# A change to a kernel

A Trainium2 kernel in Tile. Each change is traced through the code before it is run; then its result is given, and at the end why.

## The inputs

From the reference program:

~~~python
D_MODEL = 1024
BATCH = 1
SEQ = 1024
DEPTH = 2
DEC_BATCH = 1
DEC_SEQ = 1024
PAST_LEN = 128
GRID_W = 64
D_MIX = D_MODEL
D_POOL = D_MODEL // 4
POOL_GROUPS = 4
POOL_GW = D_POOL // POOL_GROUPS
POOL_WINDOWS = (2, 4, 8, 16)
HEAD_DIM = 64
N_Q_HEADS = (D_MODEL // 2) // HEAD_DIM
N_KV_HEADS = 2
GQA_GROUP = N_Q_HEADS // N_KV_HEADS
D_ATTN = N_Q_HEADS * HEAD_DIM
D_KV = N_KV_HEADS * HEAD_DIM
D_RG = D_MODEL // 4
RG_BLOCKS = 4
RG_BW = D_RG // RG_BLOCKS
CONV_W = 4
RG_C = 8.0
ROPE_THETA = 10000.0
Q_BLOCK = 128
EPS = 1e-6
D_IN = D_POOL + D_ATTN + 2 * D_KV + D_RG + D_MIX
kernel_name = "hymba_pool_gqa_rglru_encoder"
_drawn_inputs = setup_inputs
def setup_inputs(seed: int = 0) -> dict:
    key = jax.random.key(seed)
    ks = jax.random.split(key, 24)
    f32 = jnp.float32
    nrm = lambda k, shape, s: jax.random.normal(k, shape, f32) * s
    u_lam = jax.random.uniform(ks[20], (DEPTH, 2, D_RG), f32, 0.9, 0.999)
    s_lam = u_lam ** (1.0 / RG_C)
    return {
        "x_prompt": nrm(ks[0], (BATCH, SEQ, D_MODEL), 1.0),
        "x_sample": nrm(ks[1], (DEC_BATCH, DEC_SEQ, D_MODEL), 1.0),
        "c_prompt": nrm(ks[2], (BATCH, D_MODEL), 1.0),
        "c_sample": nrm(ks[3], (DEC_BATCH, D_MODEL), 1.0),
        "ada_w": nrm(ks[4], (DEPTH, D_MODEL, 3 * D_MODEL), 0.5 * D_MODEL ** -0.5),
        "ada_b": nrm(ks[5], (DEPTH, 3 * D_MODEL), 0.02),
        "norm_pre": 1.0 + nrm(ks[6], (DEPTH, D_MODEL), 0.05),
        "norm_post": 1.0 + nrm(ks[7], (DEPTH, D_MODEL), 0.05),
        "w_in": nrm(ks[8], (DEPTH, D_MODEL, D_IN), D_MODEL ** -0.5),
        "w_out": nrm(ks[9], (DEPTH, D_MIX, D_MODEL), D_MIX ** -0.5),
        "pool_w": nrm(ks[10], (DEPTH, POOL_GROUPS, POOL_GW, POOL_GW), POOL_GW ** -0.5),
        "pool_scale": 1.0 + nrm(ks[11], (DEPTH, D_POOL), 0.1),
        "q_norm": 1.0 + nrm(ks[12], (DEPTH, HEAD_DIM), 0.05),
        "k_norm": 1.0 + nrm(ks[13], (DEPTH, HEAD_DIM), 0.05),
        "conv_w": nrm(ks[14], (DEPTH, CONV_W, D_RG), CONV_W ** -0.5),
        "conv_b": nrm(ks[15], (DEPTH, D_RG), 0.02),
        "rg_wa": nrm(ks[16], (DEPTH, 2, RG_BLOCKS, RG_BW, RG_BW), RG_BW ** -0.5),
        "rg_ba": nrm(ks[17], (DEPTH, 2, D_RG), 0.02),
        "rg_wx": nrm(ks[18], (DEPTH, 2, RG_BLOCKS, RG_BW, RG_BW), RG_BW ** -0.5),
        "rg_bx": nrm(ks[19], (DEPTH, 2, D_RG), 0.02),
        "rg_lambda": jnp.log(s_lam) - jnp.log1p(-s_lam),
    }
def setup_inputs(seed=0):
    import zlib
    import numpy as np
    out = dict(_drawn_inputs(seed))
    spreads = {}
    factors = {'pool_scale': 4.587,
     'q_norm': 8.0,
     'k_norm': 8.0,
     'rg_ba': 64.0,
     'rg_bx': 33.183,
     'conv_b': 3.135}
    for name, (base, spread) in spreads.items():
        noise = np.random.default_rng([zlib.crc32(name.encode()), seed]).standard_normal(out[name].shape)
        drawn = base * np.exp(spread * noise) if base else spread * noise
        out[name] = __import__('jax').numpy.asarray(drawn.astype(out[name].dtype))
    for name, factor in factors.items():
        out[name] = (out[name] * factor).astype(out[name].dtype)
    return out
~~~

## The kernel

This version passes the check below. Parts that the changes do not touch are left out, as marked.

~~~python
from bisect import insort
from contextlib import ExitStack
import concourse.bass as bass
import concourse.tile as tile
from concourse import mybir
from concourse._compat import with_exitstack
from concourse.masks import make_identity
F32 = mybir.dt.float32
F32R = mybir.dt.float32r
F16 = mybir.dt.float16
I32 = mybir.dt.int32
AF = mybir.ActivationFunctionType
ALU = mybir.AluOpType
AX = mybir.AxisListType
P = 128
D = 1024
T = 1024
NK = D // P
HD = 64
EPS = 1e-6
DEPTH = 2
C_POOL, C_Q, C_K, C_V, C_RG, C_GATE = 0, 256, 768, 896, 1024, 1280
PSHIFT = 9.704060527839234
R_ADAB, R_NPRE, R_NPOST, R_PSC, R_CW, R_CB, R_BA, R_BX, R_LAM = 0, 24, 32, 40, 42, 50, 52, 56, 60
TUNE = [
# ... lines 26 to 44 stand in the diff
LAYER = [
    dict(fly=5, keep=2, wfly=1, wfrom=(0, 0), wrank=95.9, ada=-9.6, akeep=4),
    dict(fly=4, keep=3, wfly=1, wfrom=(1, 0), wrank=136.8, ada=81.4, akeep=7),
]
LAT = {
    "P": dict(P=0.0, A=0.197, D=0.196, G=0.2, S=0.2), "A": dict(P=0.06, A=0.14, D=0.14, G=0.06, S=0.14),
    "D": dict(P=0.2, A=0.17, D=0.13, G=0.155, S=0.15), "G": dict(P=0.13, A=0.075, D=0.06, G=0.06, S=0.1),
    "X": dict.fromkeys("PADGS", 0.1),
}
PARTS = {}
# ... lines 55 to 60 stand in the diff
class Order:
    def __init__(self, pools):
        self.now = 0.0
        self.free_at = dict.fromkeys("PADGSX", 0.0)
        self.ready, self.last, self.home = {}, {}, {}
# ... lines 66 to 71 stand in the diff
    def spawn(self, rank, gen):
        self.live.append([rank, gen, None])
    def eligible(self, n):
        if n is None:
            return 0.0
        eng, on, bufs, keep, cond = n
        if cond is not None and not cond():
            return None
# ... lines 80 to 85 stand in the diff
            if k and p not in self.avail and self.claims[p] < k:
                return None
            if k:
                t = max(t, a[k - 1])
        if "|" in eng:
            t = max(t, min(self.free_at[e] - self.tune[e] for e in eng.split("|")))
        else:
# ... lines 93 to 100 stand in the diff
        while self.live:
            best = None
            for z in self.live:
                t = self.eligible(z[2])
                if t is None:
                    continue
                key = (max(t, self.now), z[0])
                if best is None or key < best[0]:
                    best = (key, z)
            if best is None and not self.tight:
                self.tight = True
                continue
            if best is None:
                raise RuntimeError(f"no stream can go on at {self.now}: {[(z[0], z[1].__name__, z[2][2:4], z[2][4] and z[2][4]()) for z in self.live]}"
                    f" {({p: len(a) for p, a in self.avail.items()}, self.claims, sorted(self.home))}")
            self.tight = False
            (self.now, _), z = best
            try:
                z[2] = next(z[1])
            except StopIteration:
                self.live.remove(z)
# ... lines 122 to 130 stand in the diff
        if port:
            t = self.port(e, t, dur)
            self.held.append((t, t + dur, e))
            if len(self.held) > 80:
# ... lines 135 to 144 stand in the diff
            u = max((b for a, b, w in self.held if w != e and a < t + dur - 0.05 and b > t + 0.02), default=None)
            if u is None:
                return t
            t = u
    def clock(self, t):
# ... lines 150 to 154 left out
    def dma(self, dur, outs, ins, hold, tail, e="S"):
        t = max(self.now, self.free_at[e], self.lanes[self.issued % 8])
        for ap in ins:
            t = max(t, self.there(ap.name, "S"))
        for ap in outs:
            t = max(t, self.last.get(ap.name, 0.0))
        x = max(t + 1.3, self.free_at["X"])
        self.free_at["X"] = x + dur
        self.free_at[e] = max(t + hold, x + dur - (1.8 if hold > 1.0 else 9.0))
        t = x + dur + tail
        self.lanes[self.issued % 8] = t
        self.issued += 1
        for ap in (*ins, *outs):
            self.last[ap.name] = max(self.last.get(ap.name, 0.0), t)
        for ap in outs:
            self.ready.setdefault(ap.name, {})["X"] = t
    def mark(self, name, *tiles):
        self.ready[name] = {}
        for x in tiles:
            for w, t in self.ready[key(x)].items():
                self.ready[name][w] = max(self.ready[name].get(w, 0.0), t)
        return Mark(name)
    def claim(self, name, n, sticky=False):
        self.claims[name] = self.claims.get(name, 0) + n
        if sticky:
            self.sticky.add(name)
    def unclaim(self, name):
        self.claims.pop(name)
    def take(self, pool, tile):
        self.avail.get(pool, self.avail["s"]).pop(0)
        self.home[tile.name] = pool
        if pool not in self.avail:
            self.claims[pool] -= 1
            assert self.claims[pool] >= 0, pool
# ... lines 189 to 194 stand in the diff
                self.claims[pool] += 1
def need(eng="", on=(), cond=None, keep=0, **bufs):
    return eng, on, bufs, keep, cond
def cols(ap):
    n = 1
    for x in ap.shape[1:]:
        n *= x
    return n
@with_exitstack
def tile_hymba_encoder(
    ctx: ExitStack,
    tc: tile.TileContext,
    x_prompt: bass.AP,
    x_sample: bass.AP,
    c_prompt: bass.AP,
    c_sample: bass.AP,
    ada_w: bass.AP,
    ada_b: bass.AP,
    norm_pre: bass.AP,
    norm_post: bass.AP,
    w_in: bass.AP,
    w_out: bass.AP,
    pool_w: bass.AP,
    pool_scale: bass.AP,
    q_norm: bass.AP,
    k_norm: bass.AP,
    conv_w: bass.AP,
    conv_b: bass.AP,
    rg_wa: bass.AP,
    rg_ba: bass.AP,
    rg_wx: bass.AP,
    rg_bx: bass.AP,
    rg_lambda: bass.AP,
    rope_cos: bass.AP,
    rope_sin: bass.AP,
    edge_rcnt: bass.AP,
    y_prompt: bass.AP,
    y_sample: bass.AP,
    nsl: int = 2 * DEPTH,
# ... lines 234 to 250 stand in the diff
        uid[0] += 1
        return f"{s}_{uid[0]}"
    def slot(shape, dt, name, pool="s"):
        return od.take(pool, sp.tile(shape, dt, tag="s", name=nm(name)))
    def half(shape, dt, name):
        return od.take("h", hp_.tile(shape, dt, tag="h", name=nm(name)))
# ... lines 257 to 267 stand in the diff
        if rhs.dtype == F32:
            d = max(4 * n * 0.000417, 0.214) if out.shape[0] == P else 0.26
        else:
            d = {128: 0.0025 + n * 0.000418, 64: 0.0135 + n * 0.000208, 32: 0.02 + n * 0.000095}[out.shape[0]]
        od.op("P", d, [out], [lhsT, rhs])
    def tp(out, in_, idn):
        nc.tensor.transpose(out, in_, idn)
        od.op("P", 0.125 if in_.dtype == F32 else 0.06, [out], [in_])
    table = {}
    def act(out, in_, func, accum=None, scale=None, bias=None):
        kw = {k: v for k, v in (("scale", scale), ("bias", bias), ("accum_out", accum)) if v is not None}
        nc.scalar.activation(out=out, in_=in_, func=func, **kw)
        ptr = [x for x in (scale, bias) if isinstance(x, bass.AP)]
        d = (0.051 if psum(in_) else 0.093) + cols(in_) * 0.000833 + 0.093 * (len(ptr) + (accum is not None))
        if func in (AF.Sqrt, AF.Exp, AF.Tanh) and table.get("t") != (func == AF.Sqrt):
            table["t"] = func == AF.Sqrt
            d += 1.28
        od.op("A", d, [out] + ([accum] if accum is not None else []), [in_] + ptr)
    def fast(*aps):
        return not any(psum(a) for a in aps)
    def tt(out, a, b, op, e="D"):
        eng = {"D": nc.vector, "G": nc.gpsimd}[e]
        eng.tensor_tensor(out=out, in0=a, in1=b, op=op)
        n = cols(out)
# ... lines 292 to 298 stand in the diff
            d = 0.148 + 0.00255 * n
        else:
            d = 0.148 + (0.001665 if b.ap[-1][0] == 0 or len(b.ap) > 2 and any(s == 0 for s, _ in b.ap[1:]) else 0.002105) * n
        od.op(e, d, [out], [a, b], e == "G" or fast(a, b))
    def ts(out, a, s1, s2, op0, op1=None, e="D"):
        eng = {"D": nc.vector, "G": nc.gpsimd}[e]
        if op1 is None:
            eng.tensor_scalar(out=out, in0=a, scalar1=s1, scalar2=None, op0=op0)
# ... lines 307 to 313 stand in the diff
        ptr = [s] if isinstance(s, bass.AP) else []
        od.op("D", 0.07 + 0.06 * len(ptr) + 0.00104 * cols(out), [out], [a, b] + ptr, fast(a, b))
    def copy(out, a):
        nc.vector.tensor_copy(out, a)
        od.op("D", 0.07 + (0.00052 if fast(a) else 0.00104) * cols(out), [out], [a], fast(a) and cols(out) % 2 == 0)
    def red(out, a, op, **kw):
        nc.vector.tensor_reduce(out=out, in_=a, op=op, **{"axis": AX.X, **kw})
        od.op("D", 0.07 + 0.00104 * cols(a), [out], [a])
    def recip(out, a):
        nc.vector.reciprocal(out=out, in_=a)
        od.op("D", 0.07 + 0.0061 * cols(a), [out], [a])
    def scan(out, a, b, op0, op1):
        nc.vector.tensor_tensor_scan(out=out, data0=a, data1=b, initial=0.0, op0=op0, op1=op1)
        od.op("D", 0.07 + 0.00214 * cols(a), [out], [a, b], True)
    def dma(out, in_, e="S"):
        {"S": nc.sync, "A": nc.scalar}[e].dma_start(out=out, in_=in_)
        write, read = (x.space == bass.MemoryType.DRAM for x in (out, in_))
        sb = in_ if write else out
        d = max(0.02, sb.shape[0] * cols(sb) * (2 if sb.dtype == F16 else 4) / 360e3)
        hold, tail = (0.38, 5.9 if cols(sb) == 1 else 0.05) if write else (0.45, 0.95) if read else (0.63, 0.3)
        od.dma(d, [out], [in_], hold, tail, e)
    def dma_t(out, in_):
        nc.sync.dma_start_transpose(out=out, in_=in_)
        od.dma(2.3 * cols(in_) / 2048, [out], [in_], 1.7, 0.6)
    def soonest(*choice):
        def end(c):
            t = max(od.free_at[c[0]], od.now)
            if c[0] in "DG":
                t = od.port(c[0], t, c[1])
            return t + c[1] - (c[2] if len(c) > 2 else od.tune["slack"] if c[0] == "G" else 0.0)
        return min(choice, key=end)[0]
    def sub_any(out, a, b, *slack):
        n = cols(out)
        tt(out, a, b, ALU.subtract, soonest(("D", 0.00104 * n), ("G", 0.0022 * n, *slack)))
    def copy_any(out, a):
        n = cols(out)
        if soonest(("D", 0.00052 * n), ("A", 0.00083 * n + 0.1)) == "D":
            copy(out, a)
        else:
            act(out, a, AF.Copy)
    def mul_any(out, a, s):
        n = cols(out)
        if soonest(("D", 0.00052 * n), ("A", 0.00083 * n + 0.19)) == "D":
            ts(out, a, s, None, ALU.mult)
        else:
            act(out, a, AF.Copy, scale=s)
# ... lines 360 to 374 left out
    ident = cp.tile([P, P], F32, name="ident")
# ... lines 376 to 382 left out
    junk = cp.tile([P, 1024], mybir.dt.bfloat16, name="junk")
# ... lines 384 to 386 left out
    def x_src(n, t):
        return x_in[n % 2][t * P:(t + 1) * P, :] if n < 2 else x_mid[n % 2][t]
# ... lines 389 to 401 left out
        ps = bank("tot")
# ... lines 403 to 408 left out
    G = {}
# ... lines 410 to 428 left out
        ps = bank("prT")
# ... lines 430 to 440 left out
        act(w, az, AF.Exp, scale=-1.0)
# ... lines 442 to 459 left out
    def silu_c():
        yield need("S", h=1, cond=lambda: G.get("adas", 0) >= START["crow"])
        cr = half([16, P], F32, "crow")
# ... lines 463 to 465 left out
        ps = bank("cT")
# ... lines 467 to 472 left out
        act(th, ct, AF.Tanh, scale=0.5)
# ... lines 474 to 482 left out
    def ada_gen(l, groups, rank, keep):
        if ("mod", l) not in G:
            G["mod", l] = cp.tile([P, 24, 2], F32, name=f"mod{l}")
        mod = G["mod", l]
# ... lines 487 to 496 left out
        yield need(cond=lambda: "sc" in G)
        for g in groups:
# ... lines 499 to 509 left out
            row = half([P, 512], F32, "modr")
            act(row, ps, AF.Copy)
            yield need("P", [row])
            pt = ps[:, :8]
            for j in range(4):
                mm(pt[:, 2 * j:2 * j + 2], row[:, j * P:(j + 1) * P], pick, True, True)
            yield need("D", [ps], cond=lambda: l in PT)
            m = mod[:, 4 * g:4 * g + 4, :]
            tt(m, pt.rearrange("p (c s) -> p c s", s=2),
               PT[l][:, R_ADAB + 4 * g:R_ADAB + 4 * g + 4].unsqueeze(2).broadcast_to([P, 4, 2]), ALU.add)
            free(ps, row)
            if g == 3:
                gpre = cp.tile([P, 8, 2], F32, name=f"gpre{l}")
# ... lines 523 to 529 stand in the diff
                for s in range(2):
                    tt(gpo[:, :, s], mod[:, 16:24, s], PT[l][:, R_NPOST:R_NPOST + 8], ALU.mult)
                for s in range(2):
                    yield need("P", [gpo], b=1, h=1)
                    ps = bank("gpT")
                    tp(ps[:8, :P], gpo[:, :, s], ident)
                    yield need("D", [ps])
                    gr = half([8, P], F32, "gpr")
                    copy(gr, ps[:8, :P])
                    yield need("S", [gr])
                    gs = dr.tile([D], F32, name=f"gscr{l}{s}")
# ... lines 541 to 560 stand in the diff
        stt(b2, gpre.rearrange(flat), 1024.0, gpre.rearrange(flat), ALU.mult, ALU.mult)
        tt(c2, shift.rearrange(flat), shift.rearrange(flat), ALU.mult)
        tt(b2, b2, c2, ALU.add)
        red(sq, b2, ALU.add)
        sh = cp.tile([P, 1], F32, name=f"sh{l}")
        yield from scale_gen(sq, sh, 16384.0)
        G["hs", l] = sh
    def tables_gen(n):
        l = n // 2
# ... lines 570 to 576 stand in the diff
        gb = half([P, 2, HD], F32, "gb")
        tabs = {key: slot([P, 2, 8, HD], F32, "tab" + key) for key in "kq"}
        dma(cosb, rope_cos.rearrange("(t p) d -> p t d", p=P))
        dma(sinb, rope_sin.rearrange("(t p) d -> p t d", p=P))
        dma(gb[:, 0, :], q_norm[l].partition_broadcast(P))
        dma(gb[:, 1, :], k_norm[l].partition_broadcast(P))
        yield need("D", [gb])
        mx, r = small(2, "gm"), small(2, "gr")
        red(mx, gb, ALU.max, apply_absolute_value=True)
# ... lines 586 to 588 left out
        for i in range(2):
            ts(gb[:, i, :], gb[:, i, :], r[:, i:i + 1], 1024.0, ALU.mult, ALU.mult)
        sc = cp.tile([P, 1], F32, name=f"qksc{n}")
        ts(sc, mx[:, 0:1], mx[:, 1:2], 0.125 * 2.0 ** -20, ALU.mult, ALU.mult)
        G["qksc", n] = sc
        yield need("G", [cosb, sinb, gb])
        for i, key in ((1, "k"), (0, "q")):
            tab = tabs[key]
            g = gb[:, i, :]
# ... lines 598 to 601 left out
            G["tab" + key, n] = tab
        free(cosb, sinb, gb)
    def rgw_gen(n):
        l = n // 2
# ... lines 606 to 612 stand in the diff
        lo = slot([P, 2, 2, 2, P], F32R, "rglo")
        nc.gpsimd.memset(raw.rearrange("p a b c d -> p (a b c d)"), 0.0)
        od.op("G", 0.9, [raw], [])
        if n == 0:
# ... lines 617 to 619 left out
        for kind, src in enumerate((rg_wa, rg_wx)):
            for z in range(2):
                for h in range(2):
                    dma(raw[64 * h:64 * h + 64, z, kind, :, 64 * h:64 * h + 64],
                        src[l, z].rearrange("(c h) d e -> h d c e", h=2)[h])
        if n % 2 == 0:
            for h in range(2):
                dma(pw[64 * h:64 * h + 64, :, 64 * h:64 * h + 64], pool_w[l].rearrange("(c h) d e -> h d c e", h=2)[h])
        yield need("A", [raw])
        f = "p a b c d -> p (a b c d)"
        copy_any(hi.rearrange(f), raw.rearrange(f))
        yield need("D|G", [hi])
        sub_any(lo.rearrange(f), raw.rearrange(f), f32(hi.rearrange(f)))
        free(raw)
        G["rgw", n] = (hi, lo)
# ... lines 635 to 640 stand in the diff
        def load(j):
            yield need(s=8, cond=lambda: G.get("adas", 0) >= START["x"][j])
            xs = []
            for t in range(4 * j, 4 * j + 4):
                yield need("SX")
                xt = slot([P, D], F32, "xt")
                dma(xt, x_src(0, t))
                xs.append(xt)
            xT[j] = [slot([P, 2, 512], F32, "xT") for _ in range(4)]
            PARTS.update((x.name, 512) for x in xT[j])
            for k in range(NK):
                xT[j, k] = xT[j][k // 2][:, k % 2, :]
            for t in range(4):
                spawn(rank, norm(j, xs, t))
        def norm(j, xs, t):
            ss, rs = small(1, "ss"), small(1, "rs")
            yield need("A", [xs[t]])
            act(junk, xs[t], AF.Square, accum=ss)
            yield need("G", [ss])
            ts(rs, ss, 1.0 / D, EPS, ALU.mult, ALU.add, "G")
            tt(rs, rs, neghalf[:, :1], ALU.pow, "G")
            yield need("D", [rs])
            ts(xs[t], xs[t], rs, None, ALU.mult)
            done[j] = done.get(j, 0) + 1
            if done[j] == 4:
                yield from turn(j, xs)
        def turn(j, xs):
            H[0, j] = od.take("H", hT_.tile([P, 2, NK, 512], F16, tag="H", name=nm("hT")))
            PARTS[H[0, j].name] = 512
            G["hc", 0, j] = True
            for k in range(NK):
                yield need("P", xs, b=1)
                ps = bank("xT")
# ... lines 674 to 682 stand in the diff
                        act(xT[j, k], ps, AF.Identity, scale=g, bias=b)
                else:
                    copy_any(xT[j, k], ps)
                free(ps)
                spawn(rank - 0.1 + 0.01 * k, modulate(j, k))
            free(*xs)
# ... lines 689 to 699 stand in the diff
                    act(hi, x, AF.Identity, scale=g, bias=b)
                yield need("D", [x])
# ... lines 702 to 792 stand in the diff
    WD, WU = {}, {}
    def wsplit_gen(n, c0, ncol, key, rank, keep):
        l, first = n // 2, n % 2 == 0
        kper = 1024 // ncol
        nt = NK // kper
        w = []
        def unscale(s):
            yield need("D", [s], cond=lambda: ("hs", l) in G)
            c = small(1, "c")
            tt(c, s, G["hs", l], ALU.mult)
            u = cp.tile([P, 3], F32, name=nm("wu"))
# ... lines 804 to 806 left out
            WU[(l, *key)] = u
        if first:
            yield need("SX", s=2 * nt, keep=keep)
            raw = [slot([P, kper, ncol], F32, "wraw") for _ in range(nt)]
            w += [slot([P, 2, kper, ncol], F16, "w") for _ in range(nt)]
# ... lines 812 to 824 left out
            for i in range(nt):
                yield from split_any(w[i][:, 0].rearrange(flat), w[i][:, 1].rearrange(flat), raw[i].rearrange(flat), s)
                free(raw[i])
                if n + 1 < nsl:
                    yield need("S", [w[i]])
                    WD[n + 1, key, i] = dr.tile([P, 2, kper, ncol], F16, name=nm("wd"))
# ... lines 831 to 836 left out
        yield need(cond=lambda: (l, *key) in WU)
        def get(k):
            t = w[k // kper]
            return t[:, 0, k % kper, :], t[:, 1, k % kper, :]
        get.tiles = w
        get.u = WU[(l, *key)]
        W[(n, *key)] = get
    VF = {}
    QS, KS, QT, KT = {}, {}, {}, {}
    def rope_gen(n, ps, nh, tab, t0, epsc, done):
# ... lines 847 to 857 left out
        ss, rs = small(8, "qss")[:, :2 * nh], small(8, "qrs")[:, :2 * nh]
        th = "p t (h d) -> p (t h) d"
        red(ss, sq.rearrange(th, d=HD), ALU.add)
# ... lines 861 to 872 left out
        tt(t1.rearrange(th, d=HD), t1.rearrange(th, d=HD), rs.unsqueeze(2).broadcast_to([P, 2 * nh, HD]), ALU.mult,
           soonest(("D", 0.00104 * n_), ("G", 0.0022 * n_)))
        free(sq)
        yield need("", [t1])
        if nh == 4:
            g, j, t4, qs = done("q")
# ... lines 879 to 883 left out
        else:
            for kv in range(2):
                ks = KS[n, kv]
# ... lines 887 to 893 left out
    def qk_transpose(src, out, key):
# ... lines 895 to 904 left out
        pairs = t.rearrange("p (b u) c -> p b u c", u=2)
# ... lines 906 to 908 left out
    def qkv_gen(n, g, rank):
        tk = ("tabk" if g == 0 else "tabq", n)
        yield need(cond=lambda: (n, "qkv", g) in W)
# ... lines 912 to 920 left out
        def rope(ps, tp_):
            j = tp_ // 2
            def done(what):
# ... lines 924 to 928 left out
                if cnt[0] == 4:
                    if g == 0:
                        for kv in range(2):
                            spawn(rank, qk_transpose(KS.pop((n, kv)), KT, (n, kv)))
# ... lines 933 to 935 left out
            if g == 0:
                yield need("A", [ps])
                act(VF[n][:, 2 * tp_:2 * tp_ + 2, :], ps.rearrange("p (t c) -> p t c", t=2)[:, :, P:256], AF.Copy)
            yield need(cond=lambda: tk in G)
            yield from rope_gen(n, ps, 4 if g else 2, G[tk], 2 * tp_, epsc, done)
        for tp_ in range(4):
            j = tp_ // 2
            t4 = (2 * tp_) % 4
            if g and tp_ % 2 == 0:
                yield need(s=1)
                QS[n, g, j] = slot([P, 2, 4, 4, HD], F16, "qs")
            yield need("P", b=1, **h_there(n, (2 * tp_, 2 * tp_ + 1), 0))
            ps = bank("qkv")
            for t in range(2):
# ... lines 950 to 956 stand in the diff
                    mm(o, hi[:, c0:c0 + P], whi, k == 0, False)
                    mm(o, hi[:, c0:c0 + P], wlo, False, False)
                    mm(o, lo[:, c0:c0 + P], whi, False, k == NK - 1)
            spawn(rank, rope(ps, tp_))
# ... lines 961 to 963 left out
    def vprep_gen(n):
# ... lines 965 to 967 left out
        mx, m1, e, r = [small(1, "vm") for _ in range(4)]
        red(mx, flat, ALU.max, apply_absolute_value=True)
        yield need("P", [mx], b=1)
        ps = bank("vm")
        tp(ps[:1, :P], mx, ident)
# ... lines 973 to 1003 left out
    def attn_gen(n, rank):
        SUM, TMP, O, DONE = {}, {}, {}, {}
        fly = [0]
        def unit(i, S):
# ... lines 1008 to 1018 left out
            hh = slot([P, 2, 1024], F16, "hh", "u")
# ... lines 1020 to 1088 left out
        yield need(s=nfly + 2, cond=lambda: G.get(("rgc", n)) == 1 and G["side", n] >= TUNE[n]["s0"])
        od.claim("u", nfly + 2, True)
        for i in range(NU):
# ... lines 1092 to 1100 left out
            S = bank2("S")
# ... lines 1102 to 1104 left out
            for f in range(2):
                rows = slice(64 * f, 64 * f + 64)
# ... lines 1107 to 1113 left out
        yield need(cond=lambda: fly[0] == 0)
        od.unclaim("u")
    MIX = {}
    YS = {}
    def chunk_mm(n, w, j, out):
        yield need("P", b=1, **h_there(n, range(4 * j, 4 * j + 4)))
        ps = bank("ch")
        for k in range(NK):
            if k % 2 == 0:
                yield need("P")
            hi, lo = hT(n, j, k)
# ... lines 1125 to 1129 left out
    def gate_gen(n, c, w, rank):
        yield need(s=1)
        sg = slot([P, T], F32, "sg")
        cnt, done = [0], [0]
# ... lines 1134 to 1136 left out
        def tail(j, ps):
# ... lines 1138 to 1144 left out
            v, ss = sg[:, j * 512:(j + 1) * 512], YS[n][:, j, c:c + 1]
# ... lines 1146 to 1165 left out
        yield need(s=4)
# ... lines 1167 to 1227 left out
    def rg_gen(n, cc, w, rank):
        pt = PT[n // 2]
        yield need(s=8, cond=lambda: ("rgw", n) in G)
        G["rgc", n] = cc
        u, xc = slot([P, T], F32, "ru"), slot([P, T], F32, "rxc")
        more = [slot([P, T], F32R, "rxh"), slot([P, T], F32R, "rxl")] + [slot([P, T], F32, "rt") for _ in range(4)]
# ... lines 1234 to 1246 left out
    def rg_tail(n, cc, cw, u, xc, xhi, xlo, *rt):
# ... lines 1248 to 1256 left out
        yield need(cond=lambda: ("rgw", n) in G)
        ghi, glo = G["rgw", n]
        A, TH, E = {}, {}, {}
        for z in range(2):
            zc = 2 * z + cc
            t = {}
            for kind in range(2):
                t[kind] = rt[2 * z + kind]
                for j in range(2):
                    yield need("P", [xhi, xlo, ghi, glo], b=1)
                    ps = bank("rg")
                    xs = slice(j * 512, (j + 1) * 512)
# ... lines 1269 to 1312 left out
        yield need(cond=lambda: (n, "qkv", 0) in W or ("qkvd", n, 0) in G or ("side", n) in G)
# ... lines 1314 to 1320 left out
        yield need(cond=lambda: ("hc", n, 1) in G)
# ... lines 1322 to 1369 left out
        yield need(cond=lambda: G.get(("side", n), 0) >= TUNE[n]["wos"])
# ... lines 1371 to 1394 left out
        yield need(cond=lambda: n in SY)
# ... lines 1396 to 1406 left out
    def wout_gen(n, rank):
        l, s = divmod(n, 2)
        left = {}
        cl = f"d{n}"
# ... lines 1411 to 1417 left out
        def tile_gen(t, S, tiles):
            ts_ = slice(t * P, (t + 1) * P)
# ... lines 1420 to 1432 left out
            ss, rs = small(2, "oss"), small(1, "ors")
# ... lines 1434 to 1437 left out
            o, xt = slot([P, D], F32, "ot", cl), slot([P, D], F32, "xres", cl)
# ... lines 1439 to 1464 left out
        for t in range(8):
            if t in (0, 3, 6):
                yield need(b=2, cond=lambda: t == 0 or G.get(("ot", n)) == 8)
                tiles = [bank("W") for _ in range(2)]
                S = tiles
# ... lines 1470 to 1486 left out
        yield need(cond=lambda: ("qkvd", 0, 1) in G)
        yield from ada_gen(0, (4, 5), START["ada"], START["keep"])
    def ada1_gen():
        yield need(cond=lambda: ("wt", 0) in G)
# ... lines 1491 to 1496 left out
        yield need(cond=lambda: ("sided", n - 1) in G)
        yield from hprep_gen(n, 100 * n + TUNE[n]["h"])
    def qw_gen(n):
# ... lines 1500 to 1503 left out
        keep = TUNE[n]["qkeep"]
# ... lines 1505 to 1507 left out
        yield need(cond=lambda: ("qkvd", n, 0) in G)
# ... lines 1509 to 1511 left out
        yield need(cond=lambda: G.get(("rgc", n)) == 1)
# ... lines 1513 to 1553 left out
def kernel(**inputs):
# ... lines 1555 to 1563 left out
    for name, a in every.items():
        arrays[f"in_{name}_dram"] = a
        args.append(nc.dram_tensor(f"in_{name}_dram", a.shape, _mybir.dt.from_np(a.dtype), kind="ExternalInput").ap())
    for i, (shape, dtype) in enumerate(_OUTS):
        dt = _mybir.dt.from_np(_np.dtype(dtype))
        args.append(nc.dram_tensor(f"out_{i}_dram", shape, dt, kind="ExternalOutput").ap())
# ... lines 1570 to 1573 left out
~~~

## The check

Each version is built for the chip and then run in the instruction-level simulator with its race detector on. The run must end, and the outputs must be finite and agree with the reference within bounds. A version can fail by a data race, a semaphore race, a deadlock, NaN or inf, wrong values, a read of memory that it has not written, or a refusal by the build. The simulator fills memory that was never written with NaN and refuses most reads of bytes that still belong to an earlier tile. Tile gives a tile its slot at its first write; tiles of one tag take their slots in the order in which the code first writes them, while other ready work may be reordered; a deadlock over slots is found when the kernel is built.

## Change 1, to the kernel above

~~~diff
--- before.py
+++ after.py
@@ -26,19 +26,19 @@
     dict(h=-40.6, tab=-88.8, rgw=-14.1, qw=-19.1, q=50.1, main=50.7, v=29.0, rgt=35.7, attn=31.7,
          wprep=39.6, wo=64.7, side=66.9, gate=2.07, ysc=82.0, ysp=74.4, w=-3.2, work=6, ds=3, nfly=7,
          s0=7, pace=(4, 56), wos=8, deep=3, f_major=2, spare=3, qkeep=4, wkeep=4, wokeep=0, slack=1.56,
-         hslack=2.12, margin=0.35, P=0.6, A=0.3, D=0.6, G=1.25, S=1.15, X=2.5),
+         hslack=2.12, nb=4, np=3, margin=0.35, P=0.6, A=0.3, D=0.6, G=1.25, S=1.15, X=2.5),
     dict(h=-68.5, tab=-62.9, rgw=-35.0, qw=-64.1, q=-61.9, main=64.2, v=-177.1, rgt=20.6, attn=-40.2,
          wprep=130.4, wo=39.5, side=65.0, gate=1.4, ysc=41.6, ysp=112.1, w=79.4, work=10, ds=2, nfly=5,
          s0=1, pace=(16, 64), wos=11, deep=3, f_major=7, spare=3, qkeep=5, wkeep=0, wokeep=2, slack=2.9,
-         hslack=3.89, margin=0.05, P=0.44, A=0.525, D=0.525, G=1.0, S=1.61, X=2.75),
+         hslack=3.89, nb=4, np=3, margin=0.05, P=0.44, A=0.525, D=0.525, G=1.0, S=1.61, X=2.75),
     dict(h=-55.4, tab=-67.4, rgw=-39.2, qw=-41.5, q=-16.9, main=29.5, v=29.0, rgt=42.2, attn=-26.1,
          wprep=68, wo=111.4, side=71.5, gate=0.71, ysc=125.6, ysp=98.1, w=96.9, work=10, ds=2, nfly=7,
          s0=4, pace=(14, 42), wos=9, deep=2, f_major=5, spare=4, qkeep=3, wkeep=2, wokeep=2, slack=1.78,
-         hslack=1.74, margin=0.3, P=0.675, A=1.43, D=0.675, G=0.625, S=0.37, X=0.99),
+         hslack=1.74, nb=4, np=3, margin=0.3, P=0.675, A=1.43, D=0.675, G=0.625, S=0.37, X=0.99),
     dict(h=-46.8, tab=-21, rgw=-81.5, qw=-57.6, q=24.2, main=-13.0, v=65.0, rgt=57.1, attn=41.1,
          wprep=140.8, wo=-93.4, side=67.8, gate=1.48, ysc=5.4, ysp=72.8, w=67.8, work=8, ds=3, nfly=4,
          s0=3, pace=(0, 61), wos=12, deep=4, f_major=5, spare=3, qkeep=2, wkeep=0, wokeep=4, slack=2.56,
-         hslack=2.65, margin=0, P=0.71, A=0.69, D=0.69, G=1.53, S=2.1, X=0.18),
+         hslack=2.65, nb=4, np=3, margin=0, P=0.71, A=0.69, D=0.69, G=1.53, S=2.1, X=0.18),
 ]
 START = dict(x=(9, 16), xr=(-52.351018858838174, -15.14021837348157), h=-52.4, qw=-124.6, qw2=-72.5, qwa=9,
              prt=9, crow=6, prow=2, ada=82.2, keep=0)
@@ -55,6 +55,11 @@
 def key(ap):
     step = PARTS.get(ap.name)
     return f"{ap.name}/{ap.offset // step}" if step else ap.name
+def keys(ap):
+    if not ap.name.startswith("psum"):
+        return (key(ap),)
+    c = ap.offset % 4096
+    return [f"psum/{i}" for i in range(c // 512, (c + sum(s * (n - 1) for s, n in list(ap.ap)[1:])) // 512 + 1)]
 class Mark:
     def __init__(self, name):
         self.name = name
@@ -66,6 +71,7 @@
         self.avail = {p: [0.0] * n for p, n in pools.items()}
         self.held, self.lanes, self.issued = [], [0.0] * 8, 0
         self.claims, self.sticky = {}, set()
+        self.banks, self.taken, self.single, self.pairs = [0.0] * 8, [False] * 8, 0, 0
         self.window, self.busy, self.warm = 0, 0.0, False
         self.live, self.tight = [], False
         self.tune = TUNE[0]
@@ -80,6 +86,12 @@
         t = 0.0
         for p, k in bufs.items():
             k = k() if callable(k) else k
+            if p in "bS":
+                u = self.room(p, k)
+                if u is None:
+                    return None
+                t = max(t, u)
+                continue
             a = self.avail.get(p, self.avail["s"])
             if k and len(a) < k + ((0 if self.tight else keep() if callable(keep) else keep) + sum(self.claims.values()) if p == "s" else 0):
                 return None
@@ -93,8 +105,27 @@
             for e in eng:
                 t = max(t, self.free_at[e] - self.tune[e])
         for ap in on() if callable(on) else on:
-            t = max(t, self.there(key(ap), eng[0] if eng else "D") + (self.tune["margin"] if "P" in eng else 0.0))
+            for n in keys(ap):
+                t = max(t, self.there(n, eng[0] if eng else "D") + (self.tune["margin"] if "P" in eng else 0.0))
         return t
+    def room(self, p, k):
+        if p == "b":
+            a = sorted(t for t, x in zip(self.banks, self.taken) if not x)
+            return None if len(a) < k or self.single + k > self.tune["nb"] else a[k - 1]
+        if self.pairs >= self.tune["np"]:
+            return None
+        return min((max(self.banks[i:i + 2]) for i in range(7) if not any(self.taken[i:i + 2])), default=None)
+    def bank(self, k):
+        def cost(i):
+            around = sum(not self.taken[j] for j in (i - 1, i + k) if 0 <= j < 8)
+            return max(self.now, *self.banks[i:i + k], 0.0), around, i if k > 1 else -i
+        i = min((i for i in range(9 - k) if not any(self.taken[i:i + k])), key=cost)
+        self.taken[i:i + k] = [True] * k
+        if k == 1:
+            self.single += 1
+        else:
+            self.pairs += 1
+        return i
     def there(self, name, e):
         return max((t + LAT[w][e] for w, t in self.ready.get(name, {}).items()), default=0.0)
     def run(self):
@@ -122,9 +153,11 @@
     def op(self, e, dur, outs, ins, port=False):
         t = max(self.now, self.free_at[e])
         for ap in ins:
-            t = max(t, self.there(key(ap), e))
+            for n in keys(ap):
+                t = max(t, self.there(n, e))
         for ap in outs:
-            t = max(t, self.last.get(key(ap), 0.0))
+            for n in keys(ap):
+                t = max(t, self.last.get(n, 0.0))
         if e == "P":
             dur *= self.clock(t)
             self.busy += dur
@@ -135,10 +168,10 @@
                 del self.held[:40]
         self.free_at[e] = t + dur
         for ap in (*ins, *outs):
-            for n in (ap.name, key(ap)):
+            for n in (ap.name, *keys(ap)):
                 self.last[n] = max(self.last.get(n, 0.0), t + dur)
         for ap in outs:
-            for n in (ap.name, key(ap)):
+            for n in (ap.name, *keys(ap)):
                 self.ready.setdefault(n, {})[e] = t + dur
     def port(self, e, t, dur):
         while True:
@@ -189,6 +222,15 @@
         return tile
     def free(self, *tiles):
         for tile in tiles:
+            if tile.name.startswith("psum"):
+                ks = [int(n[5:]) for n in keys(tile)]
+                for i in ks:
+                    self.banks[i], self.taken[i] = self.last.get(f"psum/{i}", 0.0), False
+                if len(ks) == 1:
+                    self.single -= 1
+                else:
+                    self.pairs -= 1
+                continue
             pool = self.home.pop(tile.name)
             insort(self.avail.get(pool, self.avail["s"]), self.last.get(tile.name, 0.0))
             if pool in self.sticky and pool in self.claims:
@@ -234,17 +276,17 @@
 ):
     nc = tc.nc
     ctx.enter_context(tc.manual_schedule())
-    NS, NH, NB, NPS = 37, 8, 4, 2
+    NS, NH = 37, 8
     cp = ctx.enter_context(tc.tile_pool(name="cp", bufs=1))
     sp = ctx.enter_context(tc.tile_pool(name="sp", bufs=NS))
     hp_ = ctx.enter_context(tc.tile_pool(name="hp", bufs=NH))
     hT_ = ctx.enter_context(tc.tile_pool(name="hT", bufs=2))
     sm = ctx.enter_context(tc.tile_pool(name="sm", bufs=24))
     sums = ctx.enter_context(tc.tile_pool(name="sums", bufs=4))
-    psS = ctx.enter_context(tc.tile_pool(name="psS", bufs=NPS, space=bass.MemoryType.PSUM))
-    psB = ctx.enter_context(tc.tile_pool(name="psB", bufs=NB, space=bass.MemoryType.PSUM))
+    ps_ = ctx.enter_context(tc.tile_pool(name="ps", bufs=1, space=bass.MemoryType.PSUM))
+    banks = ps_.tile([P, 4096], F32, name="psum")
     dr = ctx.enter_context(tc.tile_pool(name="dr", bufs=1, space=bass.MemoryType.DRAM))
-    od = Order({"s": NS, "H": 2, "h": NH, "b": NB, "S": NPS})
+    od = Order({"s": NS, "H": 2, "h": NH})
     free, spawn = od.free, od.spawn
     uid = [0]
     def nm(s):
@@ -257,11 +299,13 @@
     def small(n, name, dt=F32):
         return sm.tile([P, n], dt, tag="m", name=nm(name))
     def bank(name):
-        return od.take("b", psB.tile([P, 512], F32, tag="b", name=nm(name)))
+        i = od.bank(1)
+        return banks[:, 512 * i:512 * i + 512]
     def bank2(name):
-        return od.take("S", psS.tile([P, 1024], F32, tag="S", name=nm(name)))
+        i = od.bank(2)
+        return banks[:, 512 * i:512 * i + 1024]
     def psum(ap):
-        return ap.name in od.home and od.home[ap.name] in "bS"
+        return ap.space == bass.MemoryType.PSUM
     def mm(out, lhsT, rhs, start, stop):
         nc.tensor.matmul(out, lhsT, rhs, start=start, stop=stop)
         n = cols(rhs)
@@ -292,7 +336,9 @@
         if e == "D":
             d = 0.07 + 0.00104 * n
         elif op == ALU.pow:
-            d = 0.3 + 0.1645 * n
+            d = 0.356 + 0.16 * n
+        elif n <= 8:
+            d = 0.23
         elif out.dtype == F16:
             d = 0.148 + 0.00188 * n
         elif out.ap[-1][0] == 2:
@@ -307,7 +353,7 @@
         else:
             eng.tensor_scalar(out=out, in0=a, scalar1=s1, scalar2=s2, op0=op0, op1=op1)
         ptr = [x for x in (s1, s2) if isinstance(x, bass.AP)]
-        d = 0.07 + 0.06 * len(ptr) + (0.00052 if fast(a) else 0.00104) * cols(out) if e == "D" else 0.162 + 0.083 * len(ptr)
+        d = 0.07 + 0.06 * len(ptr) + (0.00052 if fast(a) else 0.00104) * cols(out) if e == "D" else 0.21 + 0.083 * len(ptr)
         od.op(e, d, [out], [a] + ptr, e == "G" or fast(a) and cols(out) % 2 == 0)
     def stt(out, a, s, b, op0, op1):
         nc.vector.scalar_tensor_tensor(out=out, in0=a, scalar=s, in1=b, op0=op0, op1=op1)
@@ -523,7 +569,8 @@
                 for s in range(2):
                     stt(gpre[:, :, s], mod[:, 8:16, s], 1.0, PT[l][:, R_NPRE:R_NPRE + 8], ALU.add, ALU.mult)
                 G["mod", l, "h"] = gpre, mod[:, 0:8, :]
-                spawn(rank + (5 if l == 0 else 0), h_rows_gen(l, gpre, mod[:, 0:8, :]))
+                if l:
+                    spawn(rank, columns(l))
                 yield from h_scale_gen(l, gpre, mod[:, 0:8, :])
             if g == 5:
                 gpo = cp.tile([P, 8, 2], F32, name=f"gpo{l}")
@@ -541,20 +588,6 @@
                     dma(gs.rearrange("(c p) -> c p", p=P), gr)
                     free(ps, gr)
                     G["gscr", l, s] = gs
-    def h_rows_gen(l, gpre, shift):
-        yield need("P", [gpre, shift], b=1)
-        ps = bank("hrT")
-        for i in range(4):
-            tp(ps[:8, i * P:(i + 1) * P], (gpre, shift)[i % 2][:, :, i // 2], ident)
-        yield need("D", [ps], h=1)
-        rows = half([8, 4, P], F32, "hrow")
-        copy(rows, ps[:8, :].rearrange("k (r c) -> k r c", c=P))
-        free(ps)
-        yield need("S", [rows])
-        d = dr.tile([4, D], F32, name=f"hrow{l}")
-        dma(d.rearrange("r (k c) -> k r c", c=P), rows)
-        free(rows)
-        G["hrow", l] = d
     def h_scale_gen(l, gpre, shift):
         b2, c2, sq = small(16, "hb"), small(16, "hc"), small(1, "hq")
         flat = "p k s -> p (k s)"
@@ -570,7 +603,7 @@
         if n:
             yield need(cond=lambda: ("sided", n - 1) in G)
         else:
-            yield need(cond=lambda: "hgb" in G)
+            yield need(cond=lambda: ("hgb", 0) in G)
         yield need("SX", s=4, h=1, keep=0 if n else 2)
         cosb = slot([P, 8, HD], F32, "cosb")
         sinb = slot([P, 8, HD], F32, "sinb")
@@ -606,7 +639,7 @@
         if n:
             yield need(cond=lambda: ("sided", n - 1) in G and G.get("pooled", 0) == 2 * n)
         else:
-            yield need(cond=lambda: "hgb" in G)
+            yield need(cond=lambda: ("hgb", 0) in G)
         yield need("SX", s=3)
         raw = slot([P, 2, 2, 2, P], F32, "rgraw")
         hi = slot([P, 2, 2, 2, P], F32R, "rghi")
@@ -635,6 +668,13 @@
     H = {}
     def spare(n):
         return lambda: TUNE[n]["spare"] if n and ("yd", n - 1) not in G else 0
+    def columns(l):
+        yield need("D", lambda: [G["hs", l]], cond=lambda: ("hs", l) in G)
+        gpre, shift = G["mod", l, "h"]
+        gb = cp.tile([P, 2, 8, 2], F32, name=f"hgb{l}")
+        ts(gb[:, 0], gpre, G["hs", l], None, ALU.mult)
+        ts(gb[:, 1], shift, G["hs", l], None, ALU.mult)
+        G["hgb", l] = gb
     def h0_gen(rank):
         xT = {}
         done = {}
@@ -674,9 +714,9 @@
                 for t in range(4):
                     tp(ps[:, t * P:(t + 1) * P], xs[t][:, k * P:(k + 1) * P], ident)
                 yield need("A|D", [ps])
-                if "hgb" in G:
+                if ("hgb", 0) in G:
                     done["h", j, k] = True
-                    g, b = (G["hgb"][:, i, k, 0:1] for i in range(2))
+                    g, b = (G["hgb", 0][:, i, k, 0:1] for i in range(2))
                     if soonest(("D", 0.66), ("A", 0.66)) == "D":
                         ts(xT[j, k], ps, g, b, ALU.mult, ALU.add)
                     else:
@@ -689,11 +729,11 @@
         def modulate(j, k):
             x = xT[j, k]
             hi, lo = hT(0, j, k)
-            yield need("A|D", lambda: [x, G["hgb"]], cond=lambda: "hgb" in G)
+            yield need("A|D", lambda: [x, G["hgb", 0]], cond=lambda: ("hgb", 0) in G)
             if ("h", j, k) in done:
                 copy_any(hi, x)
             else:
-                g, b = (G["hgb"][:, i, k, 0:1] for i in range(2))
+                g, b = (G["hgb", 0][:, i, k, 0:1] for i in range(2))
                 if soonest(("D", 0.46), ("A", 0.7)) == "D":
                     ts(hi, x, g, b, ALU.mult, ALU.add)
                 else:
@@ -702,91 +742,73 @@
                 ts(x, x, g, b, ALU.mult, ALU.add)
             yield need("D|G", [x, hi])
             sub_any(lo, x, hi, TUNE[0]["hslack"])
-            G["hk", j, k] = od.mark(f"hk{j}_{k}", hi, lo)
+            G["hk", 0, j, k] = od.mark(f"hk0_{j}_{k}", hi, lo)
             done["m", j] = done.get(("m", j), 0) + 1
             if done["m", j] == 8:
                 free(*xT[j])
-                for t in range(4 * j, 4 * j + 4):
-                    G["ht", 0, t] = od.mark(f"ht0_{t}", H[0, j])
-        def columns():
-            yield need("D", lambda: [G["hs", 0]], cond=lambda: ("hs", 0) in G)
-            gpre, shift = G["mod", 0, "h"]
-            gb = cp.tile([P, 2, 8, 2], F32, name="hgb")
-            ts(gb[:, 0], gpre, G["hs", 0], None, ALU.mult)
-            ts(gb[:, 1], shift, G["hs", 0], None, ALU.mult)
-            G["hgb"] = gb
-        spawn(-99.9, columns())
+        spawn(-99.9, columns(0))
         spawn(START["xr"][0], load(0))
         spawn(START["xr"][1], load(1))
-        yield need(cond=lambda: "hgb" in G)
+        yield need(cond=lambda: ("hgb", 0) in G)
     def hprep_gen(n, rank):
         l, s = divmod(n, 2)
-        cl, cr = f"h{n}", f"r{n}"
-        work = TUNE[n]["work"]
-        row = {}
-        left = [8]
-        def rows():
-            yield need("SX", cond=lambda: ("hrow", l) in G, **{cr: 2})
-            g, b = slot([P, D], F32, "grow", cr), slot([P, D], F32, "brow", cr)
-            dma(g, G["hrow", l][2 * s].partition_broadcast(P))
-            dma(b, G["hrow", l][2 * s + 1].partition_broadcast(P))
-            yield need("D", [b], cond=lambda: ("hs", l) in G)
-            ts(b, b, G["hs", l], None, ALU.mult)
-            row["g"], row["b"] = g, b
-        def token(t, xt, hh):
-            kc = "p (k c) -> p k c"
+        cl = f"h{n}"
+        done = {}
+        def norm(j, xs, t):
             ss, rs = small(1, "ss"), small(1, "rs")
-            yield need("A", [xt])
-            act(junk, xt, AF.Square, accum=ss)
+            yield need("A", [xs[t]])
+            act(junk, xs[t], AF.Square, accum=ss)
             yield need("G", [ss])
             ts(rs, ss, 1.0 / D, EPS, ALU.mult, ALU.add, "G")
             tt(rs, rs, neghalf[:, :1], ALU.pow, "G")
-            yield need("D", lambda: [rs, row["g"]], cond=lambda: "g" in row)
-            ts(rs, rs, G["hs", l], None, ALU.mult)
-            stt(xt, xt, rs, row["g"], ALU.mult, ALU.mult)
-            yield need("D|G", [xt, row["b"]])
-            tt(xt, xt, row["b"], ALU.add, soonest(("D", 1.13), ("G", 2.3, TUNE[n]["hslack"])))
-            yield need("A|D", [xt])
-            copy_any(hh[:, 0], xt.rearrange(kc, c=P))
-            yield need("D|G", [hh])
-            sub_any(hh[:, 1], xt.rearrange(kc, c=P), hh[:, 0], TUNE[n]["hslack"])
-            free(xt)
-            yield need("S", [hh])
-            j, t4 = divmod(t, 4)
-            dma_t(H[n, j].rearrange("p q k c -> p (q k) c")[:, :, t4 * P:(t4 + 1) * P], hh.rearrange("p q k c -> p (q k c)"))
-            free(hh)
-            G["ht", n, t] = od.mark(f"ht{n}_{t}", H[n, j])
-            left[0] -= 1
-            if left[0] == 0:
-                free(row["g"], row["b"])
-                od.unclaim(cl)
-                od.unclaim(cr)
-        def more():
-            for _ in range(work // 2 - 1):
-                yield need(s=2, keep=spare(n))
-                if left[0] < 2:
-                    return
-                od.claim(cl, 2, True)
-        yield need(s=4, keep=spare(n))
-        od.claim(cl, 2, True)
-        od.claim(cr, 2)
-        spawn(rank - 0.2, more())
-        spawn(rank - 0.1, rows())
-        for t in range(8):
-            if t % 4 == 0:
-                yield need(H=1)
-                H[n, t // 4] = od.take("H", hT_.tile([P, 2, NK, 512], F16, tag="H", name=nm("hT")))
-                G["hc", n, t // 4] = True
-                od.tune = TUNE[n]
-            yield need("SX", cond=lambda: n == 1 or ("xd", n - 2, t) in G, **{cl: 2})
-            xt, hh = slot([P, D], F32, "xt", cl), slot([P, 2, NK, P], F16, "hh", cl)
-            dma(xt, x_src(n, t))
-            spawn(rank + 0.01 * t, token(t, xt, hh))
+            yield need("A|D", [rs])
+            mul_any(xs[t], xs[t], rs)
+            done[j] = done.get(j, 0) + 1
+            if done[j] == 4:
+                for k in range(NK):
+                    spawn(rank - 0.1 + 0.01 * k, turn(j, k, xs))
+        def turn(j, k, xs):
+            yield need("P", xs, b=1)
+            ps = bank("xT")
+            for t in range(4):
+                tp(ps[:, t * P:(t + 1) * P], xs[t][:, k * P:(k + 1) * P], ident)
+            done["t", j] = done.get(("t", j), 0) + 1
+            if done["t", j] == 8:
+                free(*xs)
+            yield need("A|D", lambda: [ps, G["hgb", l]], cond=lambda: ("hgb", l) in G)
+            g, b = (G["hgb", l][:, i, k, s:s + 1] for i in range(2))
+            if soonest(("D", 0.72), ("A", 0.66)) == "D":
+                ts(ps, ps, g, b, ALU.mult, ALU.add)
+            else:
+                act(ps, ps, AF.Identity, scale=g, bias=b)
+            hi, lo = hT(n, j, k)
+            yield need("A|D", [ps])
+            if soonest(("D", 0.6), ("A", 0.48)) == "D":
+                copy(hi, ps)
+            else:
+                act(hi, ps, AF.Copy)
+            yield need("D", [ps, hi])
+            tt(lo, ps, hi, ALU.subtract)
+            free(ps)
+            G["hk", n, j, k] = od.mark(f"hk{n}_{j}_{k}", hi, lo)
+        for j in range(2):
+            yield need(H=1, s=4, keep=spare(n))
+            H[n, j] = od.take("H", hT_.tile([P, 2, NK, 512], F16, tag="H", name=nm("hT")))
+            PARTS[H[n, j].name] = 512
+            G["hc", n, j] = True
+            od.tune = TUNE[n]
+            od.claim(cl, 4)
+            xs = []
+            for t in range(4 * j, 4 * j + 4):
+                yield need("SX", cond=lambda: n == 1 or ("xd", n - 2, t) in G, **{cl: 1})
+                xt = slot([P, D], F32, "xt", cl)
+                dma(xt, x_src(n, t))
+                xs.append(xt)
+                spawn(rank + 0.01 * t, norm(j, xs, t % 4))
+            od.unclaim(cl)
     def h_there(n, ts_, k=None):
-        if n == 0:
-            ks = range(k or 0, 8 if k is None else k + 1)
-            return dict(on=lambda: [G["hk", ts_[0] // 4, k] for k in ks], cond=lambda: all(("hk", ts_[0] // 4, k) in G for k in ks))
-        return dict(on=lambda: [G["ht", n, t] for t in ts_], cond=lambda: all(("ht", n, t) in G for t in ts_))
+        ks = range(k or 0, 8 if k is None else k + 1)
+        return dict(on=lambda: [G["hk", n, ts_[0] // 4, k] for k in ks], cond=lambda: all(("hk", n, ts_[0] // 4, k) in G for k in ks))
     def hT(n, j, k):
         return H[n, j][:, 0, k, :], H[n, j][:, 1, k, :]
     W = {}
@@ -950,7 +972,7 @@
                 o = ps[:, t * 256:(t + 1) * 256]
                 c0 = (t4 + t) * P
                 for k in range(NK):
-                    if k % 4 == 0 or n == 0 and t == 0:
+                    if k % 4 == 0 or t == 0:
                         yield need("P", **h_there(n, (2 * tp_, 2 * tp_ + 1), k))
                     hi, lo = hT(n, j, k)
                     whi, wlo = w(k)
~~~

### Trace

1. The hunks, in order.
- `TUNE`: adds `nb=4, np=3`.
- `keys`: maps a PSUM operand to `psum/<bank>` names.
- `Order.__init__`, `eligible`, `room`, `bank`: an allocator over 8 banks, singles and adjacent pairs.
- `op`, `free`: timing per bank; `free` clears `taken`.
- Pools: `psS` and `psB` go; one tile `banks` [128, 4096] F32 replaces them. `bank` and `bank2` return slices; `psum` tests `ap.space`.
- `tt`, `ts`: duration estimates only.
- `ada_gen`: spawns `columns(l)` for l = 1; `h_rows_gen` and DRAM `hrow` go.
- `tables_gen`, `rgw_gen`, `h0_gen`: `"hgb"` becomes `("hgb", 0)`, `"hk"` gains n, the `"ht"` marks go.
- `columns(l)`: writes `hgb{l}` [128, 2, 8, 2].
- `hprep_gen`: norm, PE transposes into a bank, affine in place in PSUM, F16 hi and lo into tag `H`; `dma_t`, `grow`, `brow` and `hh` go.
- `h_there`, `qkv_gen`: waits per k for every n.

2. PSUM space. 4096 × 4 B = 16 KiB = 8 banks of 2 KiB, the same as the old 2 × 4 KiB + 4 × 2 KiB. `banks[:, 512 * i:512 * i + 512]` is one whole bank, and a pair starts at a multiple of 512. A 512-column matmul output therefore stays inside one bank.

3. The allocator by hand. Empty state, `bank(1)`: times are equal, `around` is 1 for banks 0 and 7, and `-i` picks 7. `bank(2)` picks i = 0, banks 0 and 1. Can a bank be given twice? Candidates need `not any(self.taken[i:i + k])`, and `self.taken[i:i + k] = [True] * k` follows. `free` of bank 7: c = 3584, span 511, range(7, 8), `single -= 1`. `free` of a pair at i = 3: c = 1536, (1536 + 1023) // 512 = 4, banks 3 and 4, `pairs -= 1`. With 3 pairs out, `len(a) < k` limits singles to the 2 banks left. `p in "bS"` is false for `s`, `h`, `H`, `u`, `h1`, `d0`. The attention and `wout_gen` frees are left out.

4. Ordering on a reused bank. The pool release used to order a new owner after the old readers. Is that lost? All accesses now fall on one tensor, where Tile tracks read and write dependencies and serialises any same-bank pair of two engines. A transpose into bank i thus waits for the earlier `tt(lo, ps, hi, ALU.subtract)` on bank i. The Trainium skill, "PSUM — Partial Sum Buffer", states that matmuls start and complete in program order, but that two row tiles writing one bank at once collide. Attention uses `rows = slice(64 * f, 64 * f + 64)`, and with unaligned pairs a bank may pass from f = 1 to f = 0. Between two owners stands the evacuating read: that read waits for the first write and the next write waits for the read. In the printed users, `free(ps)` follows such a read each time.

5. Written-bits. The same page says `first_mm` clears the bits of only the bank holding the output, and that VectorE or ScalarE writes leave the bits alone. Groups in different banks of `banks` do not disturb each other. In `qkv_gen`, t = 0 runs k = 0..7 on columns 0:256 before t = 1 starts with `k == 0` on 256:512, so no two groups are open in one bank. The in-place affine leaves data behind, and the printed next matmul owners open with `k == 0` or `True, True`, which overwrites it.

6. `hprep_gen`, n = 1, j = 0. `need(H=1, s=4)`, `od.claim("h1", 4)`, then t = 0..3 each take one slot, claims 4 → 0, and `unclaim` pops the name. `xs.append(xt)` precedes `spawn(... norm(j, xs, t % 4))`, so `xs[0]` exists at t = 0. For j = 1, t = 7 gives `xs[3]` of a new list. `free(*xs)` returns the slots through `self.avail.get(pool, self.avail["s"])`; the name is not sticky. The keys `j` and `("t", j)` in `done` differ. `turn` is spawned only at `done[j] == 4`, after all four `mul_any` writes.

7. `turn`. For k = 0, four transposes fill columns 0:128 to 384:512 from `xs[t][:, 0:128]`; k = 7 reads 896:1024. The bank is fully written before it is read. `free(*xs)` comes after the eighth set of transposes is traced. Operands: `ts(ps, ps, g, b, ...)` has one PSUM tensor input, an F32 output and two F32 pointer scalars. `act(ps, ps, AF.Identity, ...)` writes F32. `tt(lo, ps, hi, ...)` defaults to `e="D"`, with one PSUM input and an F16 output in SBUF. GpSimd touches only `ss`, `rs` and `neghalf`. Every operand is legal under the page's access table.

8. Values. Old: x · rs · hs · g + shift · hs, where row `2 * s` was `gpre[:, :, s]` and row `2 * s + 1` was `shift[:, :, s]`. New: `gb[:, 0] = gpre · hs` and `gb[:, 1] = shift · hs`, read at `[:, i, k, s:s + 1]`. After the transpose the partition is feature 128k + p and the column is token 128t + c, which matches `hi[:, c0:c0 + P]` in `qkv_gen`. n = 1 reads (l, s) = (0, 1), n = 2 reads (1, 0), n = 3 reads (1, 1). hi = F16(ps) and lo = ps − hi give the same split as before.

9. Writers before readers. `columns(l)` waits for `("hs", l)`; `G["mod", l, "h"]` is set before `h_scale_gen` sets it. `G["hgb", l]` is stored after both writes. `eligible` tests `cond` before it calls `on`. `od.mark(..., hi, lo)` finds its keys because `PARTS[H[n, j].name] = 512` is set at allocation. `chunk_mm` passes k = None, so ks = 0..7 and j = `ts_[0] // 4`. `qkv_gen` now waits on each k at t = 0, and t = 1 reads the same chunks. No printed line still uses `"ht"` or `"hrow"`.

10. Removed waits. `rows` waited for `("hrow", l)` and `("hs", l)`; the wait on `("hgb", l)` replaces them. The wait on `("xd", n - 2, t)` before `dma(xt, x_src(n, t))` stays.

11. Can the streams stall? `turn` takes a bank before it waits for `("hgb", l)`. For n = 1, `("hgb", 0)` comes from `h0_gen` early on. For n = 2, four `turn` streams could hold all `nb=4` singles while `ada_gen(1)` still needs one. `ada1_gen` starts at `("wt", 0)`, whereas `hprep_gen(2)` needs `("sided", 1)` and the `("xd", 0, t)` outputs, which are later gates. Separately, `qkv_gen` holds a bank while it waits for `hk` of k + 1, and `turn` needs a single too, which it frees without further banks. Banks held by `rope` until its tables exist could leave `turn` fewer singles. The spawn order is left out, so a stall is possible but not shown.

12. SBUF grows by the 128 B of `hgb1`; no sum is needed.

13. Forecast. No fault is certain on the printed lines. The possible one is the stall of step 11, which depends on unprinted timing. The riskiest new access is the reuse of a bank inside the single `banks` tile. It is closed by `not any(self.taken[i:i + k])`, by `free(ps)` after the last read, and by same-bank serialisation within one tensor. The version is expected to pass.

Verdict before the run: it passes the check (chance of passing: 70 in 100).

### Result

The version passed the check.

## Why change 1 passed

A near version read memory that it had not written, or went out of bounds:

~~~text
RuntimeError: Attempt to read data for sbuf tensor hT_1755_15233 (id: 1723) accessed memory that's potentially conflicting with
  - hT_1168_9821 (line 796, id: 1152)
~~~

From that version to this one:

~~~diff
--- before.py
+++ after.py
@@ -973,5 +973,5 @@
                 c0 = (t4 + t) * P
                 for k in range(NK):
-                    if k % 4 == 0 or n == 0 and t == 0:
+                    if k % 4 == 0 or t == 0:
                         yield need("P", **h_there(n, (2 * tp_, 2 * tp_ + 1), k))
                     hi, lo = hT(n, j, k)
~~~

The weak place is the read of `H[n, j]` in `qkv_gen`. The old `hprep_gen` marked whole tokens, so a wait at `k % 4 == 0` covered all eight chunks. The new one writes `hi, lo` per k in a separate `turn` stream and marks `G["hk", n, j, k]`; `h_there` with a given k waits for that chunk only.

The deciding rule comes from the code: the streams fix trace order, and a matmul traced before its writer has no write to depend on. `if k % 4 == 0 or t == 0:` waits for k = 0..7 on the first 128-token tile of the pair, and t = 1 reads the same chunks.

The near version kept `n == 0 and t == 0`. For n ≥ 1 it waited for k = 0 and 4 only, leaving k = 1, 2, 3, 5, 6, 7 unguarded. Tag `H` has `bufs=2`, so an unwritten chunk still belongs to the slot's earlier tile. The message matches: a read of `hT_1755_15233` conflicting with `hT_1168_9821`. The message does not name the reader, but the one line that differs guards only those `mm` calls. On the chip the matmul would likely take stale values (not run).

The trace in hindsight. The forecast was right. Step 9 decided it: `qkv_gen` "now waits on each k at t = 0, and t = 1 reads the same chunks", the line the near version lacks. Steps 3 and 4 rested on left-out attention and `wout_gen` frees; step 11 rested on the left-out spawn order. The pass settles step 11: no stream stalled for banks with `nb=4, np=3`. It also shows no race on reused banks in the simulator. Step 4's row-tile handover within one bank remains not run on the chip.

To carry over. When a change splits a tile's writer into per-chunk streams with one mark each, check that each reader's loop waits on every chunk index it reads, especially conditions that once applied to a single case such as `n == 0`.
